# A change to a kernel

A Trainium2 kernel in Tile. Each change is traced through the code before it is run; then its result is given, and at the end why.

## The inputs

From the reference program:

~~~python
D_MODEL = 1024
BATCH = 1
SEQ = 1024
DEPTH = 1
HEAD_DIM = 64
FOX_HEADS = 8
NSA_HEADS = 8
NSA_KV_GROUPS = 2
NSA_REP = NSA_HEADS // NSA_KV_GROUPS
CMP_BLOCK = 32
CMP_STRIDE = 16
CMP_HIDDEN = 256
SLC_BLOCK = 64
SLC_TOPK = 16
WINDOW = 512
Q_BLOCK = 128
REL_BUCKETS = 32
REL_MAX_DIST = 128
D_FF = 4 * D_MODEL
RMS_EPS = 1e-6
NEG_INF = -1e30
FORCED_SCORE = 1e4
SCALE = HEAD_DIM ** -0.5
FOX_W = FOX_HEADS * HEAD_DIM
NSA_W = NSA_HEADS * HEAD_DIM
KV_W = NSA_KV_GROUPS * HEAD_DIM
IN_SPLITS = (FOX_W, FOX_W, FOX_W, FOX_HEADS,
             NSA_W, KV_W, KV_W, KV_W, KV_W, KV_W, KV_W, 3 * NSA_HEADS,
             D_MODEL, D_MODEL)
IN_WIDTH = sum(IN_SPLITS)
kernel_name = "hybrid_fox_nsa_gated_block"
_drawn_inputs = setup_inputs
def setup_inputs(seed: int = 0) -> dict:
    key = jax.random.key(seed)
    ks = jax.random.split(key, 20)
    def w(k, shape, fan_in):
        return jax.random.normal(k, shape, jnp.float32) * fan_in ** -0.5
    def gain(k, shape):
        return 1.0 + 0.05 * jax.random.normal(k, shape, jnp.float32)
    nrm = lambda k, shape: jax.random.normal(k, shape, jnp.float32)
    L = DEPTH
    return {
        "x": nrm(ks[0], (BATCH, SEQ, D_MODEL)),
        "rel_bias_table": 0.5 * nrm(ks[1], (REL_BUCKETS, NSA_HEADS)),
        "g_attn": gain(ks[2], (L, D_MODEL)),
        "w_in": w(ks[3], (L, D_MODEL, IN_WIDTH), D_MODEL),
        "b_forget": 3.0 + 0.5 * nrm(ks[4], (L, FOX_HEADS)),
        "cmp_pe_k": 0.5 * nrm(ks[5], (L, CMP_BLOCK, HEAD_DIM)),
        "cmp_w1_k": w(ks[6], (L, CMP_BLOCK * HEAD_DIM, CMP_HIDDEN), CMP_BLOCK * HEAD_DIM),
        "cmp_w2_k": w(ks[7], (L, CMP_HIDDEN, HEAD_DIM), CMP_HIDDEN),
        "cmp_pe_v": 0.5 * nrm(ks[8], (L, CMP_BLOCK, HEAD_DIM)),
        "cmp_w1_v": w(ks[9], (L, CMP_BLOCK * HEAD_DIM, CMP_HIDDEN), CMP_BLOCK * HEAD_DIM),
        "cmp_w2_v": w(ks[10], (L, CMP_HIDDEN, HEAD_DIM), CMP_HIDDEN),
        "w_br_fox": w(ks[11], (L, FOX_W, D_MODEL), FOX_W),
        "w_br_nsa": w(ks[12], (L, NSA_W, D_MODEL), NSA_W),
        "w_out": w(ks[13], (L, D_MODEL, D_MODEL), D_MODEL),
        "g_mlp": gain(ks[14], (L, D_MODEL)),
        "w_ff1": w(ks[15], (L, D_MODEL, D_FF), D_MODEL),
        "w_ff2": w(ks[16], (L, D_FF, D_MODEL), D_FF),
        "g_final": gain(ks[17], (D_MODEL,)),
    }
def setup_inputs(seed=0):
    import zlib
    import numpy as np
    out = dict(_drawn_inputs(seed))
    spreads = {}
    factors = {'g_attn': 3.498, 'cmp_pe_k': 7.772}
    for name, (base, spread) in spreads.items():
        noise = np.random.default_rng([zlib.crc32(name.encode()), seed]).standard_normal(out[name].shape)
        drawn = base * np.exp(spread * noise) if base else spread * noise
        out[name] = __import__('jax').numpy.asarray(drawn.astype(out[name].dtype))
    for name, factor in factors.items():
        out[name] = (out[name] * factor).astype(out[name].dtype)
    return out
~~~

## The kernel

This version passes the check below. Parts that the changes do not touch are left out, as marked.

~~~python
import math
from contextlib import ExitStack, nullcontext
import numpy as np
import concourse.bass as bass
import concourse.tile as tile
from concourse import mybir
from concourse.masks import make_identity
F32 = mybir.dt.float32
FR = mybir.dt.float32r
BF = mybir.dt.bfloat16
AF = mybir.ActivationFunctionType
OP = mybir.AluOpType
PSUM = bass.MemoryType.PSUM
DRAM = bass.MemoryType.DRAM
P = 128
T = 1024
D = 1024
NT = 8
H = 512
HD = 64
NH = 8
# ... lines 22 to 24 left out
CPAD = 64
# ... lines 26 to 47 left out
def ap(t, off, dims):
    return bass.AP(tensor=t.tensor, offset=t.offset + off, ap=dims)
class Steps:
    def __init__(self):
        self.steps, self.late, self.ws = [], [], []
    def add(self, cost, fn, w=None):
        if w is not None:
            self.ws.append((len(self.steps), w))
        self.steps.append((cost, fn))
        if cost:
            for e in self.late:
                e[0] -= cost
            while self.late and self.late[0][0] <= 0:
                _, c, f, w = self.late.pop(0)
                self.add(c, f, w)
    def after(self, wait, cost, fn, w=None):
        if self.late:
            wait = max(wait, self.late[-1][0])
        self.late.append([wait, cost, fn, w])
# ... lines 67 to 75 left out
    out, i, j, ca, cb = [], 0, 0, 0, 0
# ... lines 77 to 87 left out
    for _, f in steps:
        f()
MM = 216.0
TR = 108.0
class Kernel:
# ... lines 93 to 96 left out
    def pools(self):
        tc, ctx = self.tc, self.ctx
        self.cp = ctx.enter_context(tc.tile_pool(name="const", bufs=1))
        self.small = ctx.enter_context(tc.tile_pool(name="small", bufs=2))
        self.dp = ctx.enter_context(tc.tile_pool(name="dram", bufs=1, space=DRAM))
        self.ps = ctx.enter_context(tc.tile_pool(name="ps", bufs=1, space=PSUM))
        self.wp = ctx.enter_context(tc.tile_pool(name="wp", bufs=2))
        self.big = ctx.enter_context(tc.tile_pool(name="big", bufs=4))
        self.accs = self.ps.tile([P, H], F32, tag="A", bufs=1, name="accs")
        self.an = 0
    def psS(self, name):
        return self.ps.tile([P, H], F32, tag="S", bufs=3, name=name)
    def psT(self, name):
        return self.ps.tile([P, H], F32, tag="T", bufs=2, name=name)
    def psA(self, name):
        self.an ^= 1
        return self.accs[:, self.an * 256:self.an * 256 + 256]
    def psP(self, name):
        return self.ps.tile([P, H], F32, tag="Pj", bufs=2, name=name)
    def mm(self, *a, **k):
        self.last = self.nc.tensor.matmul(*a, **k)
    def tr(self, *a, **k):
        self.last = self.nc.tensor.transpose(*a, **k)
    def wadd(self, parts, name, shape=(8, P), pool=None, gates=False, now=False):
        self.wq.append((parts, name, shape, pool, gates))
        if now:
            self.place(len(self.wq) - 1)
        return len(self.wq) - 1
# ... lines 125 to 130 left out
        for _, w in sorted(st.ws):
# ... lines 132 to 160 left out
    RAW, SPL = 2, 3
    early = {}
    wcap = 3
    VT, VTN = 2, 3
    def wget(self, w):
        n = self.wpos[w]
        self.wload(n + 1)
        self.wsplit(n)
        self.wload(n + self.RAW)
        self.wsplit(n + 1)
        self.wload(n + 1 + self.RAW)
        return self.wdone[n]
# ... lines 173 to 194 left out
        rows = tmp.tile([32, P], F32, tag="ot", bufs=3, name="rows")
        nc.sync.dma_start(rows[0:16], a["cmp_pe_k"].rearrange("l (t s) d -> (l t) (s d)", s=2))
        nc.sync.dma_start(rows[16:32], a["cmp_pe_v"].rearrange("l (t s) d -> (l t) (s d)", s=2))
        pt = self.psA("rowsT")
# ... lines 199 to 223 left out
        return self.big.tile([P, 8, H], dtype, tag="big", name=name)
# ... lines 225 to 229 left out
    def turn_tile(self, y, half, j, name, psf=None):
        nc = self.nc
        hi, lo = self.hT[half]
# ... lines 233 to 241 left out
    def proj(self, st, n, half, name, done, psf=None, parts=1):
        nc = self.nc
        box = {}
        w_ = H // parts
        def part(q, i):
            hi, lo = self.wget(n)
            if q == 0 and i == 0:
                box["ps"] = (psf or self.psP)(f"{name}_{half}")
            c = slice(q * w_, q * w_ + w_)
            hh, hl = self.hT[half]
            mm = [(w, h, k) for w, h in ((lo, hh), (hi, hl), (hi, hh)) for k in range(8)]
            for m in range(4 * i, 4 * i + 4):
                w, h, k = mm[m]
                self.mm(box["ps"][:, c], w[:, k, :], h[:, k, c], start=m == 0, stop=m == 23)
            if q == parts - 1 and i == 5:
                done(box["ps"])
# ... lines 258 to 261 left out
    def proj_half(self, st, n, half, name, done, psf=None):
# ... lines 263 to 269 left out
        one = self.small.tile([P, 1], F32, tag="ss", name="warm")
# ... lines 271 to 283 left out
        for _ in range(self.WARM):
# ... lines 285 to 287 left out
        gb = fp.tile([P, T], F32, tag="cb", bufs=1, name="g_attn_b")
# ... lines 289 to 291 left out
        self.wgate = self.wp.tile([P, 8, P], FR, tag="wh", bufs=self.SPL, name="wh_g")
# ... lines 293 to 327 left out
        q0, q1 = split(qs[0], self.AT0), split(qs[1], self.AT1_)
# ... lines 329 to 343 left out
        box = {}
# ... lines 345 to 366 left out
                self.gate = cp.tile([P, NT, 24], F32, name="gate")
# ... lines 368 to 402 left out
            on = self.att.tile([8, T], F32, tag="cb", bufs=1, name="on")
# ... lines 404 to 416 left out
        first = lambda: self.tc.high_priority(offset=self.PRIO)
# ... lines 418 to 425 left out
        for half in range(2):
# ... lines 427 to 435 left out
        pt = self.psA("rel")
# ... lines 437 to 441 left out
        self.farb = self.cp.tile([P, NH], F32, name="farb")
        nc.vector.tensor_copy(self.farb, pf[:, 0:NH])
        u = fp.tile([8, 2048], F32, tag="V", bufs=2, name="u")
# ... lines 445 to 453 left out
        self.w_d = self.dp.tile([8, 32, 768], F32, name="w_d")
# ... lines 455 to 462 left out
        self.y_d = self.dp.tile([8, 16, 128], F32, name="y_d")
        nc.sync.dma_start(self.y_d, y)
    def q_pair(self, st, c0, name, out, bufs, psf=None):
        nc = self.nc
        n = self.wadd([(None, self.wcols(c0))], name)
        def done(half, ps):
            if half == 0:
                out["q"] = [self.att.tile([P, T], FR, tag="Q", bufs=bufs, name=f"Q{name}_{j}") for j in range(2)]
            c = slice(half * H, half * H + H)
            for j, q in enumerate(out["q"]):
                own = slice(64 * j, 64 * j + 64)
                oth = slice(64 - 64 * j, 128 - 64 * j)
                nc.scalar.activation(q[own, c], ps[own], AF.Copy, scale=-SCALE)
                nc.vector.scalar_tensor_tensor(q[oth, c], ps[own], -SCALE, q[own, c].bitcast(F32),
                                               OP.mult, OP.subtract)
        for half in range(2):
            self.proj_half(st, n, half, name, lambda ps, half=half: done(half, ps), psf)
    def k_pair(self, st, parts, name, alloc, late=None):
        nc = self.nc
        n = self.wadd(parts, name)
        box = {}
        def done(half, ps):
            if half == 0:
                box["k"] = alloc()
            c = slice(half * H, half * H + H)
            for j, (kk, ll) in enumerate(box["k"]):
                own = slice(64 * j, 64 * j + 64)
                oth = slice(64 - 64 * j, 128 - 64 * j)
                nc.scalar.copy(kk[own, c], ps[own])
                nc.scalar.copy(kk[oth, c], ps[own])
                nc.vector.tensor_sub(ll[own, c], ps[own], kk[own, c].bitcast(F32))
                nc.gpsimd.tensor_scalar(ll[oth, c], ll[own, c].bitcast(F32), 1.0, 1.0, op0=OP.mult, op1=OP.mult)
        for half in range(2):
# ... lines 496 to 502 left out
    def v_pair(self, st, parts, name, out, bufs, psf=None, pool=None):
        nc = self.nc
        n = self.wadd(parts, name, pool=pool)
        box = {}
        def done(half, ps):
            if half == 0:
                out["v"] = self.att.tile([P, NT, 2, P], FR, tag="V", bufs=bufs, name=f"V{name}")
            vt = self.att.tile([P, H], F32, tag="vt", bufs=self.VT, name=f"vt{name}{half}")
            nc.scalar.copy(vt, ps)
            box[half] = vt
# ... lines 513 to 521 left out
        for half in range(2):
# ... lines 523 to 527 left out
    def compress(self, st, c0, w1, w2, pecol, name, last):
        nc = self.nc
        n = self.wadd([(None, self.wcols(c0))], name)
        ns = [self.wadd([(None, w1[r * 512:r * 512 + 512, :].rearrange("(t p) j -> p t j", p=P))],
                        f"w1{name}{r}", shape=(4, 256)) for r in range(4)]
        box = {}
        def done(half, ps):
            if half == 0:
                box["eb"] = self.att.tile([P, 2, T], F32, tag="K", bufs=4, name=f"e_{name}")
                box["e"] = box["eb"][:, 0].rearrange("p (g m) -> p g m", g=2)
            pv = ps.rearrange("p (m s) -> p m s", s=2)
            for g in range(2):
                for s in range(2):
                    nc.scalar.copy(box["e"][64 * s:64 * s + 64, g, half * 256:half * 256 + 256],
                                   pv[64 * g:64 * g + 64, :, s])
# ... lines 543 to 585 left out
        for half in range(2):
            self.proj_half(st, n, half, name, lambda ps, half=half: done(half, ps))
        s1 = st[-1]
        s1.after(0, 0, lambda: blocks(0))
        for r in range(4):
            s1.after(s1.wait() + self.CW[0], 12 * 110, lambda r=r: mats(r), ns[r])
        s1.after(s1.wait() + self.CW[1], 2 * TR, turn)
        s1.after(s1.wait() + self.CW[1], 8 * 60, lambda: last(*box["hw"]))
# ... lines 594 to 596 left out
        self.vcmp = cp.tile([P, 2, P], FR, name="vcmp")
# ... lines 598 to 628 left out
        def done(half, ps):
            s = self.att.tile([P, H], F32, tag="vt", bufs=self.VT, name=f"sg{c0}_{f}{half}")
            nc.scalar.activation(s, ps, AF.Tanh, scale=0.5)
            nc.gpsimd.tensor_scalar(s, s, 0.5, 0.5, op0=OP.mult, op1=OP.add)
            nc.sync.dma_start(dst[f * P:(f + 1) * P, half * H:(half + 1) * H], s)
        for half in range(2):
# ... lines 635 to 644 left out
    def scores(self, steps, qf, kf, i, off, spans, name, done, diag=False):
# ... lines 646 to 649 left out
        def piece(pj):
# ... lines 651 to 654 left out
            last = diag and e == n
# ... lines 656 to 659 left out
            for si, (s0, s1, grp, bias, dst) in enumerate(spans):
                lo, hi = max(s0, c), min(s1, e)
# ... lines 662 to 672 left out
    def softmax(self, p, nm, name, gate=None):
        nc, sp = self.nc, self.small
        den = sp.tile([P, 1], F32, tag="den", bufs=8, name=f"den{name}")
        nc.scalar.activation(p, p, AF.Exp, bias=nm, scale=-1.0, accum_out=den)
        r = sp.tile([P, 1], F32, tag="rd", bufs=8, name=f"rd{name}")
        nc.vector.reciprocal(r, den)
        nc.gpsimd.tensor_scalar(p, p, r, 1.0 if gate is None else gate, op0=OP.mult, op1=OP.mult)
    def turn(self, blocks, dst, name, fold=None):
        nc = self.nc
        pt = self.psT(f"pt{name}")
# ... lines 683 to 685 left out
        th, tl = dst
        if fold is not None:
            up, dn = th[0:HD, fold], th[HD:P, fold]
            nc.scalar.copy(up, pt[0:HD, fold])
            nc.vector.tensor_sub(dn, pt[0:HD, fold], up.bitcast(F32))
            rest = slice(0, fold.start) if fold.start else slice(fold.stop, n)
            if rest.start == rest.stop:
                return
            src, th, tl = pt[:, rest], th[:, rest], tl[:, rest]
        else:
            src = pt[:, 0:n]
        if len(th.shape) == 3:
# ... lines 698 to 716 stand in the diff
    def row_tile(self, g, name):
# ... lines 718 to 724 stand in the diff
        state = {"first": True}
        def turn(c):
            blocks, alloc, uses, *fold = chunks[c]
            tiles = alloc()
            b = blocks()
            self.turn(b, tiles[0], f"{acc_name}_{c}", *fold)
# ... lines 731 to 745 stand in the diff
        for c in range(nch + 2):
            if c < nch:
                steps.append((4 * TR, lambda c=c: turn(c)))
            if c >= 2:
                steps.append((4 * 109, lambda c=c: mats(c - 2)))
        return steps
    def fox_unit(self, h, g, qf, kf, vf):
        nc = self.nc
        j = h % 2
        rows, s1 = {}, []
        def load_bias():
            if g == self.gorder[0]:
                self.cb = self.att.tile([P, T], F32, tag="cb", bufs=1, name=f"cb{h}")
# ... lines 759 to 761 left out
        for x, i in enumerate((2 * g, 2 * g + 1)):
            n = P * (i + 1)
            nm = f"f{h}_{i}"
            def dst(x=x, nm=nm):
# ... lines 766 to 772 left out
        chunks = []
        a = 2 * g
        def pt():
            th, tl = self.pt_tile(f"f{h}_{g}")
            return (th, tl), th, tl
        def dg():
            dh, dl = self.diag[self.dn % len(self.diag)]
            self.dn += 1
            return (dh[:, P:H], dl[:, P:H]), dh, dl
        for t in range(0, a, 2):
            chunks.append((lambda t=t: [blk(0, t), blk(1, t), blk(0, t + 1), blk(1, t + 1)], pt,
                           lambda b, t=t: [(v(t), b[1][:, 0:256], b[2][:, 0:256], 256),
                                           (v(t + 1), b[1][:, 256:512], b[2][:, 256:512], 256)]))
        chunks.append((lambda: [blk(1, a + 1), blk(0, a), blk(1, a)], dg,
# ... lines 787 to 793 stand in the diff
        for d in range(n):
            t = pool.tile([P, 2, H], FR, tag=f"diag{d}", bufs=1, name=f"diag{len(zs)}{d}")
            for z in zs:
                for x in range(2):
# ... lines 798 to 908 stand in the diff
                        [(start[min(u, len(units))], 1, cum[k]) for k, u in holds])
        def rate():
            done, lo, hi = cum[self.fed], 0.0, 1e9
            for t, kind, c in bounds:
                slope = (c - done) / max(t - self.att_ns, 500.0)
                if kind == 0 and c > done:
                    if slope > hi:
                        return hi
                    lo = max(lo, slope)
                elif kind == 1 and c >= done and t > self.att_ns:
                    if slope < lo:
                        return lo
                    hi = min(hi, slope)
            return lo
        def free():
            return self.fed < min([len(feed)] + [k for k, u in holds if self.unit < u])
        trail = []
# ... lines 926 to 931 stand in the diff
                with self.tc.issue_after(trail[0][1]):
                    feed[self.fed - 1][1]()
# ... lines 934 to 942 stand in the diff
                self.owed += c * rate()
                while free() and self.owed >= 0.5 * (cum[self.fed + 1] - cum[self.fed]):
                    one()
        prev, mark = [], 0.0
        for self.unit, (s1, s2, k) in enumerate(units + [([], [], len(feed))]):
            while self.fed < k:
                one()
            if self.unit in calls:
                calls[self.unit]()
            while prev and free() and self.att_ns + cum[self.fed] - mark < (self.LAT if self.unit > 1 else self.LAT1):
                one()
            both = interleave(s1, prev, self.LEAD)
            at = max([i for i, x in enumerate(both) if any(x is y for y in s1)], default=-1) + 1
            emit(both[:at])
            mark = self.att_ns + cum[self.fed]
# ... lines 958 to 963 stand in the diff
    def attention(self):
        nc, tc, a = self.nc, self.tc, self.a
        self.of_d = self.dp.tile([512, T], F32, name="of_d")
        self.on_d = self.dp.tile([512, T], F32, name="on_d")
        self.ga_d = self.dp.tile([D, T], F32, name="ga_d")
        self.gb_d = self.dp.tile([D, T], F32, name="gb_d")
        def fox_qkv(st, p):
# ... lines 971 to 975 left out
            psf = self.psS if len(st) == 4 else None
# ... lines 977 to 984 left out
        pairs = [fox_qkv(qs4, 0)]
        for st in qs4:
            self.commit(st)
        gl = [(O_GA, f, self.ga_d) for f in range(8)] + [(O_GB, f, self.gb_d) for f in range(8)]
        dl, holds = [0], []
# ... lines 990 to 997 left out
        f0, f2, kvs, qs = Steps(), Steps(), [{}, {}], []
        two = lambda g, c0, c1: [(slice(0, HD), self.wcols(c0 + g * HD, HD)),
                                 (slice(HD, P), self.wcols(c1 + g * HD, HD))]
        def nsa_k(st, g, late=None):
# ... lines 1002 to 1012 left out
        def nsa_v(st, g):
            self.v_pair((st,), two(g, O_VS, O_VW), f"nv{g}", kvs[g], 2)
        def nsa_q(st, p):
            out = {}
            self.q_pair((st,), O_NQ + p * P, f"nq{p}", out, 4, None if p else self.psS)
            qs.append(out)
        nsa_k(f0, 0)
        nsa_q(f0, 0)
        nsa_v(f0, 0)
# ... lines 1022 to 1044 stand in the diff
        while gl:
            self.branch_gate((fa, fb), *gl.pop(0))
        f2.flush()
        base = len(f2.steps)
        f2.ws += [(base + i, w) for i, w in fa.ws]
        f2.steps += fa.steps
        f2.add(0, self.load_of)
# ... lines 1052 to 1066 stand in the diff
            self.att = fp
            self.phase_a([st.steps for st in qs4])
            self.make_diag(fp, 1, (0,))
            with tc.issue_after(self.turned[1]), tc.issue_after(self.last.ins):
                u = self.rel_tables()
            for q, st in enumerate(qs4[2:]):
                if q:
                    with tc.issue_after(self.logs):
# ... lines 1075 to 1079 left out
            units = []
            for h in range(NH):
                o, j = pairs[h // 2], h % 2
                for g in self.gorder:
                    units.append((*self.fox_unit(h, g, lambda o=o, j=j: o["q"][j], lambda o=o, j=j: o["k"][j],
                                                 lambda o=o: o["v"]), dl[h // 2]))
# ... lines 1086 to 1104 stand in the diff
                tail += f2.steps[k][0]
            self.attend(units, f2.steps[:k], holds2, {self.ON3: lambda: self.load_on((3,))})
            run(f2.steps[k:])
    NGATE = 6
    DM = 8000.0
# ... lines 1110 to 1156 stand in the diff
            nc.vector.tensor_mul(sg, ps, sg)
            nc.sync.dma_start(self.ga_d[f * P:(f + 1) * P, half * H:(half + 1) * H], sg)
        box = {}
        def stage(f, half):
            if f < self.FST:
                sg = self.att.tile([P, H], F32, tag="vt", bufs=self.VT, name=f"msf{f}{half}")
            else:
                if not box:
                    box["t"] = self.att.tile([P, 4, H], F32, tag="V", bufs=2, name="msf")
                sg = box["t"][:, 2 * (f % 2) + half]
            nc.sync.dma_start(sg, self.ga_d[f * P:(f + 1) * P, half * H:(half + 1) * H])
            return sg
        self.branch(st, self.a["w_br_fox"], stage, "f", lambda: self.of, done)
    def load_of(self):
        self.of = [self.big_tile(f"of{half}") for half in range(2)]
        self.load_o(self.of, self.of_d, range(4), "of")
    def merge(self):
# ... lines 1174 to 1178 left out
        xp = self.o4 = self.ctx.enter_context(tc.tile_pool(name="o4", bufs=8))
        box = {}
        mrg = [None, None]
        st = Steps()
        def done(f, half, ps, sg):
            sg, pf = sg
            nc.vector.tensor_mul(sg, ps, sg)
            nc.vector.tensor_add(sg, sg, pf)
            if mrg[half] is None:
                mrg[half] = (hx_tile(f"mh{half}") if half else self.big_tile("mh0"), hx_tile(f"ml{half}"))
            th, tl = (t[:, f] for t in mrg[half])
            nc.scalar.copy(th, sg)
            nc.vector.tensor_sub(tl, sg, th.bitcast(F32))
        def stage(f, half):
            if f < 2:
                if not box:
                    box["t"] = self.big_tile("msn", F32)
                c = 4 * f + 2 * half
                t = box["t"][:, c:c + 2]
            else:
                t = xp.tile([P, 2, H], F32, tag="o", name=f"msn{f}{half}")
            for x, d in enumerate((self.gb_d, self.ga_d)):
                nc.sync.dma_start(t[:, x], d[f * P:(f + 1) * P, half * H:(half + 1) * H])
            return t[:, 0], t[:, 1]
# ... lines 1203 to 1205 left out
        for r, blocks in enumerate(self.WO):
# ... lines 1207 to 1216 left out
        def wpart(acc, xx, w, k0, t, first, last):
            hi, lo = self.wget(w)
# ... lines 1219 to 1240 left out
            def part(n, i):
                u, ch = blocks[n]
                mine = [x for x in range(8) if blocks[x][1] == ch]
                first, last = n == mine[0], n == mine[-1]
                if first:
                    wide = (i < 2, ch == 1, ch == 0)[r]
                    acc[ch, i] = (self.psS if wide else self.psP)(f"wo{r}{ch}{i}")
                th, j = divmod(i, 4)
                wpart(acc[ch, i], mrg[th], wo[r, u, ch], 2 * u, slice(j * P, j * P + P), first, last)
                if last:
                    x1_done(i, ch, acc[ch, i])
# ... lines 1252 to 1259 left out
        V = self.hv = {}
# ... lines 1261 to 1265 left out
        def dest(key, j, alloc, whole=False):
# ... lines 1267 to 1325 left out
        done, self.defer = self.defer, None
# ... lines 1327 to 1332 left out
    WO = ([(u, ch) for ch in range(2) for u in range(4)],
# ... lines 1334 to 1339 left out
    LEADU = 4
# ... lines 1341 to 1370 left out
        hi = self.wp.tile([P, n, P], FR, tag="wh", bufs=self.SPL, name=f"w1h{u}{g}")
        lo = self.wp.tile([P, n, P], FR, tag="wl", bufs=self.SPL, name=f"w1l{u}{g}")
# ... lines 1373 to 1379 left out
            p, q = (self.wp.tile([P, 8, P], F32, tag="wr", bufs=self.RAW, name=f"ss{x}_{u}") for x in range(2))
# ... lines 1381 to 1424 left out
        def act(c, src=None):
            nc.scalar.activation(c, c if src is None else src, AF.Relu)
            nc.scalar.activation(c, c, AF.Square)
        def add(n, bank):
            self.added = nc.vector.tensor_add(U[n], U[bank], U[n]).ins
            act(U[n])
# ... lines 1431 to 1447 left out
            add_to("s1", nc.vector.tensor_add, "h21", "h22")
            add_to("s2", nc.vector.tensor_sub, "s1", "h11")
# ... lines 1450 to 1455 left out
        order = [(u, i) for u in range(self.LEADU) for i in range(2, 7)]
# ... lines 1457 to 1471 left out
    G = 4
# ... lines 1473 to 1477 left out
        W, ops, banks, box = {}, {}, {}, {"n": 0}
# ... lines 1479 to 1531 left out
        one = [self.psS, self.psS, self.psS, self.psX]
        two = [self.psT, self.psT, self.psP, self.psP]
# ... lines 1534 to 1595 left out
            x = self.wp.tile([P, D], F32, tag=tag, bufs=self.RAW if tag == "wr" else self.SPL, name=f"x2_{i}")
# ... lines 1597 to 1639 left out
def host_arrays(inputs):
    arrays = {}
    for name in _INS:
        a = np.ascontiguousarray(inputs[name])
        if name in _ONE_LAYER:
            a = a.reshape(a.shape[1:])
        arrays[name] = a
    arrays["onehot"] = bucket_onehot()
    return arrays
# ... lines 1649 to 1655 stand in the diff
        aps[name] = nc.dram_tensor(f"in_{name}_dram", a.shape, mybir.dt.from_np(a.dtype),
                                   kind="ExternalInput").ap()
    out = nc.dram_tensor("out_0_dram", (T, D), F32, kind="ExternalOutput").ap()
    with tile.TileContext(nc, schedule_with_timeline_sim=True) as tc:
        build(tc, aps, out)
    r = _run(nc, [arrays], core_ids=[0])
    return r.results[0]["out_0_dram"].reshape(1, T, D)
~~~

## The check

Each version is built for the chip and then run in the instruction-level simulator with its race detector on. The run must end, and the outputs must be finite and agree with the reference within bounds. A version can fail by a data race, a semaphore race, a deadlock, NaN or inf, wrong values, a read of memory that it has not written, or a refusal by the build. The simulator fills memory that was never written with NaN and refuses most reads of bytes that still belong to an earlier tile. Tile gives a tile its slot at its first write; tiles of one tag take their slots in the order in which the code first writes them, while other ready work may be reordered; a deadlock over slots is found when the kernel is built.

## Change 1, to the kernel above

~~~diff
--- before.py
+++ after.py
@@ -698,19 +698,22 @@
             src = src.rearrange("p (a b) -> p a b", b=th.shape[2])
         nc.scalar.copy(th, src)
         nc.vector.tensor_sub(tl, src, th.bitcast(F32))
-    def finish(self, pa, dst, j, q0, name):
-        nc = self.nc
-        own = slice(64 * j, 64 * j + 64)
-        oth = slice(64 - 64 * j, 128 - 64 * j)
+    def finish(self, pa, js, dst, q0, name):
+        nc = self.nc
         t = self.att.tile([P, 256], F32, tag="ot", bufs=3, name=f"ot{name}")
-        nc.scalar.copy(t[own], pa[oth])
-        nc.vector.tensor_add(t[own], pa[own], t[own])
+        for n, j in enumerate(js):
+            own = slice(64 * j, 64 * j + 64)
+            oth = slice(64 - 64 * j, 128 - 64 * j)
+            c = slice(256 * n, 256 * n + 256)
+            nc.scalar.copy(t[own], pa[oth, c])
+            nc.vector.tensor_add(t[own], pa[own, c], t[own])
+        rows = slice(64 * js[0], 64 * js[-1] + 64)
         if dst is not None:
-            nc.sync.dma_start(dst[:, q0:q0 + 256], t[own])
+            nc.sync.dma_start(dst[:, q0:q0 + 256], t[rows])
             return
         on, c = self.on[q0 // H], slice(q0 % H, q0 % H + 256)
-        nc.scalar.copy(on[own, 3, c], t[own])
-        nc.vector.tensor_sub(on[own, 7, c], t[own], on[own, 3, c].bitcast(F32))
+        nc.scalar.copy(on[rows, 3, c], t[rows])
+        nc.vector.tensor_sub(on[rows, 7, c], t[rows], on[rows, 3, c].bitcast(F32))
     def pt_tile(self, name):
         t = self.att.tile([P, 2, H], FR, tag="PT", bufs=3, name=f"PT{name}")
         return t[:, 0], t[:, 1]
@@ -718,7 +721,7 @@
         if g < 2:
             return self.att.tile([P, H], F32, tag="P0", bufs=2, name=name)
         return self.att.tile([P, T], F32, tag="P1", bufs=2, name=name)
-    def pv(self, chunks, acc_name, done):
+    def pv(self, chunks, acc_name, done, whole=False):
         nc = self.nc
         box = {}
         nch = len(chunks)
@@ -731,15 +734,16 @@
             box[c] = tiles
         def mats(c):
             if state["first"]:
-                box["acc"] = self.psA("acc" + acc_name)
+                box["acc"] = self.accs if whole else self.psA("acc" + acc_name)
             us = chunks[c][2](box[c])
             acc = box["acc"]
             for x, (w, th, tl, n) in enumerate(us):
                 end = c == nch - 1 and x == len(us) - 1
+                o = n(acc) if callable(n) else acc[:, 0:n]
                 if tl is not None:
-                    self.mm(acc[:, 0:n], w, tl, start=state["first"], stop=False)
+                    self.mm(o, w, tl, start=state["first"], stop=False)
                     state["first"] = False
-                self.mm(acc[:, 0:n], w, th, start=False, stop=end)
+                self.mm(o, w, th, start=False, stop=end)
             if c == nch - 1:
                 done(acc)
         steps = []
@@ -787,7 +791,7 @@
                        lambda b: [(v(a + 1), b[1][:, 0:256], b[2][:, 0:256], 256),
                                   (v(a), b[1][:, 256:512], b[2][:, 256:512], 256)]))
         dst = self.of_d[h * HD:(h + 1) * HD, :]
-        s2 = self.pv(chunks, f"f{h}_{g}", lambda acc: self.finish(acc, dst, j, g * 256, f"f{h}_{g}"))
+        s2 = self.pv(chunks, f"f{h}_{g}", lambda acc: self.finish(acc, (j,), dst, g * 256, f"f{h}_{g}"))
         return s1, s2
     def make_diag(self, pool, n, zs):
         self.diag, self.dn = [], 0
@@ -798,111 +802,108 @@
                     self.nc.gpsimd.tensor_scalar(t[:, x, z * P:(z + 1) * P], self.zero, 1.0, 1.0,
                                                  op0=OP.mult, op1=OP.mult)
             self.diag.append((t[:, 0], t[:, 1]))
-    def nsa_unit(self, h, g, qf, ksf, kwf, vf):
-        nc = self.nc
-        j, g_ = h % 2, h // 4
+    def nsa_unit(self, p, g, qf, ksf, kwf, vf):
+        nc = self.nc
+        g_ = p // 2
         rows, s1 = {}, []
+        a, b = 2 * g, 2 * g + 1
         def load_bias():
-            if g == self.order(h)[0]:
-                self.ww = self.att.tile([P, 640], F32, tag="ww", bufs=2, name=f"ww{h}")
-                for x in range(4):
-                    nc.sync.dma_start(self.ww[32 * x:32 * x + 32],
-                                      ap(self.w_d, h * 32 * 768 + 127 - 32 * x, [[767, 32], [1, 640]]))
-            rows["ww"] = self.ww
+            if g == self.order(p)[0]:
+                self.wc = self.att.tile([P, 2, 120], F32, tag="wcmp", bufs=2, name=f"wcmp{p}")
+                for x in range(8):
+                    nc.sync.dma_start(self.wc[16 * x:16 * x + 16],
+                                      ap(self.y_d, p * 4096 + 7 - x, [[128, 16], [2048, 2], [1, 120]]))
+                self.ww = []
+                for j in range(2):
+                    w = self.att.tile([P, 640], F32, tag="ww", bufs=3, name=f"ww{2 * p + j}")
+                    for x in range(4):
+                        nc.sync.dma_start(w[32 * x:32 * x + 32],
+                                          ap(self.w_d, (2 * p + j) * 32 * 768 + 127 - 32 * x, [[767, 32], [1, 640]]))
+                    self.ww.append(w)
+            rows["ww"], rows["wc"] = self.ww, self.wc
+        def row(kind, j, x, w, tag, nm):
+            if (kind, j, x) not in rows:
+                rows[kind, j, x] = self.att.tile([P, w], F32, tag=tag, bufs=2, name=nm)
+            return rows[kind, j, x]
         s1.append((0, load_bias))
-        a, b = 2 * g, 2 * g + 1
-        for x, i in enumerate((a, b)):
-            n = P * (i + 1)
-            nm = f"n{h}_{i}"
-            gt = lambda br, i=i: self.gate[:, i, 3 * h + br:3 * h + br + 1]
-            t0 = max(0, i - 4)
-            nw = P * (i + 1 - t0)
-            def dp(x=x, nm=nm):
-                if ("p", x) not in rows:
-                    rows["p", x] = self.row_tile(g, "p" + nm)
-                return rows["p", x]
-            def dw(x=x, nm=nm):
-                if ("w", x) not in rows:
-                    rows["w", x] = (self.att.tile([P, CPAD + 512], F32, tag="W0", bufs=2, name="w" + nm) if g < 2
-                                    else self.att.tile([P, CPAD + 640], F32, tag="W1", bufs=2, name="w" + nm))
-                return rows["w", x]
-            near = max(0, n - 2 * P)
-            spans = [(0, CPAD, "c", lambda i=i: self.wcmp[:, h, 56 - 8 * i:56 - 8 * i + CPAD],
-                      lambda dw=dw: dw()[:, 0:CPAD])]
-            if near:
-                spans.append((CPAD, CPAD + near, "s",
-                              lambda near=near: self.farb[:, h:h + 1].to_broadcast([P, near]), dp))
-            spans.append((CPAD + near, CPAD + n, "s", lambda n=n, near=near: rows["ww"][:, 640 - (n - near):640],
-                          lambda dp=dp, near=near: dp()[:, near:]))
-            def slc_done(m, x=x, n=n, nm=nm, gt=gt):
-                self.softmax(rows["w", x][:, 0:CPAD], m["c"], nm + "c", gt(0))
-                self.softmax(rows["p", x][:, 0:n], m["s"], nm + "s", gt(1))
-            self.scores(s1, qf, ksf, i, 0, spans, nm, slc_done)
-            self.scores(s1, qf, kwf, i, t0 * P,
-                        [(0, nw, "w", lambda nw=nw: rows["ww"][:, 640 - nw:640], lambda dw=dw: dw()[:, CPAD:])],
-                        nm + "w",
-                        lambda m, x=x, nw=nw, nm=nm, gt=gt: self.softmax(rows["w", x][:, CPAD:CPAD + nw], m["w"],
-                                                                         nm + "w", gt(2)))
-        sb = lambda x, t: rows["p", x][:, t * P:(t + 1) * P]
-        def wb(x, t):
+        for j in range(2):
+            h = 2 * p + j
+            for x, i in enumerate((a, b)):
+                n = P * (i + 1)
+                nm = f"n{h}_{i}"
+                gt = lambda br, i=i, h=h: self.gate[:, i, 3 * h + br:3 * h + br + 1]
+                t0 = max(0, i - 4)
+                nw = P * (i + 1 - t0)
+                big = g > 1
+                pw = P * ((3, 4), (7, 8))[big][x]
+                ww_ = CPAD + P * ((3, 4), (5, 5))[big][x]
+                dp = lambda j=j, x=x, pw=pw, nm=nm, big=big: row("p", j, x, pw, f"P{int(big)}{x}", "p" + nm)
+                dw = lambda j=j, x=x, w=ww_, nm=nm, big=big: row("w", j, x, w, f"W{int(big)}{x}", "w" + nm)
+                near = max(0, n - 2 * P)
+                spans = [(0, CPAD, "c", lambda i=i, j=j: rows["wc"][:, j, 56 - 8 * i:56 - 8 * i + CPAD],
+                          lambda dw=dw: dw()[:, 0:CPAD])]
+                if near:
+                    spans.append((CPAD, CPAD + near, "s",
+                                  lambda near=near, h=h: self.farb[:, h:h + 1].to_broadcast([P, near]), dp))
+                spans.append((CPAD + near, CPAD + n, "s",
+                              lambda n=n, near=near, j=j: rows["ww"][j][:, 640 - (n - near):640],
+                              lambda dp=dp, near=near: dp()[:, near:]))
+                def slc_done(m, j=j, x=x, n=n, nm=nm, gt=gt):
+                    self.softmax(rows["w", j, x][:, 0:CPAD], m["c"], nm + "c", gt(0))
+                    self.softmax(rows["p", j, x][:, 0:n], m["s"], nm + "s", gt(1))
+                q = lambda j=j: qf(j)
+                self.scores(s1, q, ksf, i, 0, spans, nm, slc_done)
+                self.scores(s1, q, kwf, i, t0 * P,
+                            [(0, nw, "w", lambda nw=nw, j=j: rows["ww"][j][:, 640 - nw:640],
+                              lambda dw=dw: dw()[:, CPAD:])], nm + "w",
+                            lambda m, j=j, x=x, nw=nw, nm=nm, gt=gt: self.softmax(
+                                rows["w", j, x][:, CPAD:CPAD + nw], m["w"], nm + "w", gt(2)))
+        sb = lambda j, x, t: rows["p", j, x][:, t * P:(t + 1) * P]
+        def wb(j, x, t):
             t0 = max(0, a + x - 4)
-            return rows["w", x][:, CPAD + (t - t0) * P:CPAD + (t - t0 + 1) * P]
-        cb = lambda x: rows["w", x][:, 0:P]
+            return rows["w", j, x][:, CPAD + (t - t0) * P:CPAD + (t - t0 + 1) * P]
+        cb = lambda j, x: rows["w", j, x][:, 0:P]
         vs = lambda t: vf()[:, t, 0, :]
         vw = lambda t: vf()[:, t, 1, :]
-        pairs = [(lambda t=t: vs(t), lambda t=t: [sb(0, t), sb(1, t)]) for t in range(0, a + 1)]
-        pairs += [(lambda t=t: vw(t), lambda t=t: [wb(0, t), wb(1, t)]) for t in range(max(0, a - 3), a + 1)]
-        pairs += [(lambda: self.vcmp[:, g_, :], lambda: [cb(0), cb(1)])]
-        single = a >= 4
+        four = [(0, 0), (0, 1), (1, 0), (1, 1)]
+        of = lambda x: (lambda acc: acc.rearrange("p (j x q) -> p j x q", j=2, x=2)[:, :, x])
+        two = lambda t: t.rearrange("p (j q) -> p j q", j=2)
+        def pt(nb):
+            th, tl = self.pt_tile(f"n{p}_{g}")
+            return (th[:, 0:nb], tl[:, 0:nb]), th, tl
         chunks = []
-        def pt(nb):
-            th, tl = self.pt_tile(f"n{h}_{g}")
-            return (th[:, 0:nb], tl[:, 0:nb]), th, tl
-        def dg():
-            dh, dl = self.diag[self.dn % len(self.diag)]
-            self.dn += 1
-            dv = lambda t: t.rearrange("p (a b) -> p a b", b=P)[:, 1::2, :]
-            return (dv(dh), dv(dl)), dh, dl
-        x = 0
-        while x < len(pairs) or single:
-            two = pairs[x:x + 2]
-            x += len(two)
-            one = len(two) < 2 and single
-            if one:
-                single = False
-            nb = len(two) * 256 + (P if one else 0)
-            fold = slice(256 * len(two) - 256, 256 * len(two)) if x == len(pairs) and two else None
-            def blocks(two=two, one=one):
-                r = [y for t in two for y in t[1]()]
-                return r + ([wb(0, a - 4)] if one else [])
-            def uses(bx, two=two, one=one, fold=fold):
-                r = []
-                for y, t in enumerate(two):
-                    c = slice(256 * y, 256 * y + 256)
-                    r.append((t[0](), bx[1][:, c], None if c == fold else bx[2][:, c], 256))
-                if one:
-                    c = slice(256 * len(two), 256 * len(two) + P)
-                    r.append((vw(a - 4), bx[1][:, c], bx[2][:, c], P))
-                return r
-            chunks.append((blocks, lambda nb=nb: pt(nb), uses, fold))
-        chunks.append((lambda: [sb(1, b), wb(1, b)], dg,
-                       lambda bx: [(vs(b), bx[1][:, 0:256], bx[2][:, 0:256], 256),
-                                   (vw(b), bx[1][:, 256:512], bx[2][:, 256:512], 256)]))
-        dst = self.on_d[h * HD:(h + 1) * HD, :] if h < NH - 1 else None
-        s2 = self.pv(chunks, f"n{h}_{g}", lambda acc: self.finish(acc, dst, j, g * 256, f"n{h}_{g}"))
+        for t in range(a + 1):
+            chunks.append((lambda t=t: [sb(j, x, t) for j, x in four], lambda: pt(H),
+                           lambda bx, t=t: [(vs(t), bx[1], bx[2], H)]))
+        for t in range(max(0, a - 3), a + 1):
+            chunks.append((lambda t=t: [wb(j, x, t) for j, x in four], lambda: pt(H),
+                           lambda bx, t=t: [(vw(t), bx[1], bx[2], H)]))
+        chunks.append((lambda: [cb(j, x) for j, x in four], lambda: pt(H),
+                       lambda bx: [(self.vcmp[:, g_, :], bx[1], None, H)], slice(0, H)))
+        if a >= 4:
+            chunks.append((lambda: [wb(j, 0, a - 4) for j in range(2)], lambda: pt(256),
+                           lambda bx: [(vw(a - 4), two(bx[1][:, 0:256]), two(bx[2][:, 0:256]), of(0))]))
+        chunks.append((lambda: [sb(0, 1, b), sb(1, 1, b), wb(0, 1, b), wb(1, 1, b)], lambda: pt(H),
+                       lambda bx: [(vs(b), two(bx[1][:, 0:256]), two(bx[2][:, 0:256]), of(1)),
+                                   (vw(b), two(bx[1][:, 256:H]), two(bx[2][:, 256:H]), of(1))]))
+        dst = None if (p, g) in self.KEEP else self.on_d[p * P:(p + 1) * P, :]
+        s2 = self.pv(chunks, f"n{p}_{g}", lambda acc: self.finish(acc, (0, 1), dst, g * 256, f"n{p}_{g}"), True)
         return s1, s2
+    KEEP = (3, 2), (3, 1)
     gorder = (3, 0, 2, 1)
     gorder4 = (0, 3, 2, 1)
-    def order(self, h):
-        return self.gorder4 if h == 4 else self.gorder
+    def order(self, p):
+        return self.gorder4 if p == 2 else self.gorder
     LAT = 2000.0
     def attend(self, units, feed, holds=(), calls={}):
         cum = [0.0]
         for c, _ in feed:
             cum.append(cum[-1] + c)
         start = [0.0]
+        wt = [(id(e), self.WS) for u in units for e in u[0]] + [(id(e), self.WV) for u in units for e in u[1]]
+        wt = dict(wt)
         for u in units:
-            start.append(start[-1] + sum(c for c, _ in u[0]) + sum(c for c, _ in u[1]))
+            start.append(start[-1] + self.WS * sum(c for c, _ in u[0]) + self.WV * sum(c for c, _ in u[1]))
         marks = [(start[v], u[2]) for v, u in enumerate(units)] + [(start[-1], len(feed))]
         self.fed, self.att_ns, self.owed = 0, 0.0, 0.0
         bounds = sorted([(max(t - self.DM * (k < len(feed)), 0.0), 0, cum[k]) for t, k in marks] +
@@ -926,6 +927,10 @@
         def one():
             self.owed -= cum[self.fed + 1] - cum[self.fed]
             self.fed += 1
+            if self.STATIC:
+                with self.tc.issue_after(self.last.ins):
+                    feed[self.fed - 1][1]()
+                return
             while len(trail) > 1 and trail[1][0] <= self.att_ns - self.SLACK:
                 trail.pop(0)
             if trail and trail[0][0] <= self.att_ns - self.SLACK:
@@ -934,9 +939,12 @@
             else:
                 feed[self.fed - 1][1]()
         def emit(steps):
-            for c, f in steps:
-                with self.tc.high_priority(offset=self.PRIO):
+            for e in steps:
+                c, f = e
+                with self.tc.high_priority(offset=self.PRIO), (
+                        self.tc.issue_after(self.last.ins) if self.STATIC else nullcontext()):
                     f()
+                c *= wt[id(e)]
                 self.att_ns += c
                 if c:
                     trail.append((self.att_ns, self.last.ins))
@@ -958,6 +966,8 @@
             emit(both[at:])
             prev = s2
     LAT1 = 8000.0
+    STATIC = False
+    WS, WV = 1.0, 1.0
     LEAD = 1.5
     PRIO = 1000
     SLACK = 5000.0
@@ -1022,23 +1032,22 @@
         self.commit(f0)
         nsa_q(f2, 1)
         f2.flush()
-        due, holds2 = [0] * 8 + [len(f2.steps)] * 8, []
+        due, holds2 = [0] * 4 + [len(f2.steps)] * 4, []
         while len(gl) > self.NGATE:
             self.branch_gate((f2,), *gl.pop(0))
         nsa_v(f2, 1)
         nsa_q(f2, 2)
         f2.flush()
         late = []
-        holds2.append((len(f2.steps), 15))
+        holds2.append((len(f2.steps), 7))
         nsa_k(f2, 1, late)
         f2.flush()
         for g in self.gorder4:
             due.append(late[g > 1])
-        due += [late[1]] * 4
-        holds2.append((late[0] - 1, 16))
+        holds2.append((late[0] - 1, 8))
         nsa_q(f2, 3)
         f2.flush()
-        due += [len(f2.steps)] * 8
+        due += [len(f2.steps)] * 4
         while len(gl) > 2:
             self.branch_gate((f2,), *gl.pop(0))
         fa, fb = Steps(), Steps()
@@ -1052,15 +1061,15 @@
         base = len(f2.steps)
         f2.ws += [(base + i, w) for i, w in fb.ws]
         f2.steps += fb.steps
-        holds2.append((len(f2.steps), 17))
+        holds2.append((len(f2.steps), 9))
         f2.add(0, lambda: self.load_on((0, 1)))
-        due[28] = len(f2.steps)
+        due[14] = len(f2.steps)
         base = len(f2.steps)
         self.branch_fox(f2)
         at = base + self.ON2
         f2.ws = [(i + (i >= at), w) for i, w in f2.ws]
         f2.steps.insert(at, (0, lambda: self.load_on((2,))))
-        holds2.append((at, 25))
+        holds2.append((at, 13))
         self.commit(f2)
         self.commit(f2)
         with tc.tile_pool(name="fox", bufs=2) as fp:
@@ -1086,19 +1095,15 @@
             self.attend(units, f1.steps, holds)
         with tc.tile_pool(name="nsa", bufs=2) as np_:
             self.att, self.VT = np_, self.VTN
-            self.make_diag(np_, 1, (0, 2))
-            self.wcmp = np_.tile([P, NH, 120], F32, tag="wcmp", bufs=1, name="wcmp")
-            for x in range(8):
-                nc.sync.dma_start(self.wcmp[16 * x:16 * x + 16],
-                                  ap(self.y_d, 7 - x, [[128, 16], [2048, NH], [1, 120]]))
             run(f0.steps)
             units = []
-            for h in range(NH):
-                o, j, kv = qs[h // 2], h % 2, kvs[h // 4]
-                for g in self.order(h):
-                    units.append((*self.nsa_unit(h, g, lambda o=o, j=j: o["q"][j], lambda kv=kv: kv["ks"],
-                                                 lambda kv=kv: kv["kw"], lambda kv=kv: kv["v"]),
-                                  due[4 * h + self.order(h).index(g)]))
+            for p in range(NH // 2):
+                o, kv = qs[p], kvs[p // 2]
+                for g in self.order(p):
+                    units.append((*self.nsa_unit(p, g, lambda j, o=o: o["q"][j], lambda kv=kv: kv["ks"],
+                                                 lambda kv=kv: kv["kw"], lambda kv=kv: kv["v"]), due[len(units)]))
+            self.WS, self.WV = 1.0, 1.0
+            self.STATIC = True
             tail, k = 0.0, len(f2.steps)
             while tail < self.LEAVE:
                 k -= 1
@@ -1110,47 +1115,49 @@
     CW = 3000, 2000
     LEAVE = 7000.0
     ON2 = 24
-    ON3 = 31
+    ON3 = 15
     FST = 6
     def load_o(self, tiles, src, js, name):
         nc = self.nc
         for j in js:
-            r = slice(0, HD if name == "on" and j == 3 else P)
             for half, t in enumerate(tiles):
+                c = slice(0, H)
+                if name == "on" and j == 3:
+                    c = (slice(0, 256), slice(256, H))[half]
                 raw = self.att.tile([P, H], F32, tag="vt", bufs=self.VT, name=f"or{name}{half}{j}")
-                nc.sync.dma_start(raw[r], src[j * P:j * P + r.stop, half * H:(half + 1) * H])
-                nc.scalar.copy(t[r, j], raw[r])
-                nc.gpsimd.tensor_sub(t[r, 4 + j], raw[r], t[r, j].bitcast(F32))
+                nc.sync.dma_start(raw[:, c], src[j * P:(j + 1) * P, half * H + c.start:half * H + c.stop])
+                nc.scalar.copy(t[:, j, c], raw[:, c])
+                nc.gpsimd.tensor_sub(t[:, 4 + j, c], raw[:, c], t[:, j, c].bitcast(F32))
     def load_on(self, js):
         if 0 in js:
             self.on = [self.big_tile(f"on{half}") for half in range(2)]
         self.load_o(self.on, self.on_d, js, "on")
     def branch(self, st, wa, stage, name, of, done, wide=False):
         nc = self.nc
-        for f2 in range(4):
-            n = self.wadd([(None, wa[:, f2 * 256:f2 * 256 + 256].rearrange("(k p) c -> p k c", p=P))],
-                          f"br{name}{f2}", shape=(4, 256))
-            for fx in range(2):
-                for half in range(2):
-                    f = 2 * f2 + fx
-                    box = {}
-                    def part(i, f=f, fx=fx, half=half, n=n, box=box):
-                        hi, lo = self.wget(n)
-                        if i == 0:
-                            box["sg"] = stage(f, half)
-                            psf = self.psS if wide and (2 * f + half) % 5 > 1 else self.psP
-                            box["ps"] = psf(f"br{name}{f}{half}")
-                        o = of()[half]
-                        mm = [(w, k + d) for ks in ((0, 1, 2), (3,)) for w, d in ((lo, 0), (hi, 4), (hi, 0))
-                              for k in ks]
-                        for m in range(6 * i, 6 * i + 6):
-                            w, k = mm[m]
-                            self.mm(box["ps"], w[:, k % 4, fx * P:(fx + 1) * P], o[:, k],
-                                             start=m == 0, stop=m == 11)
-                        if i == 1:
-                            done(f, half, box["ps"], box["sg"])
-                    for i in range(2):
-                        st.add(6 * MM, lambda i=i, part=part: part(i), n)
+        ns = [self.wadd([(None, wa[:, f2 * 256:f2 * 256 + 256].rearrange("(k p) c -> p k c", p=P))],
+                        f"br{name}{f2}", shape=(4, 256)) for f2 in range(4)]
+        order = [(f, half) for f in range(8) for half in range(2)]
+        if wide:
+            order = [(f, half) for half in (1, 0) for f in range(4)] + [(f, half) for f in range(4, 8) for half in (1, 0)]
+        for x, (f, half) in enumerate(order):
+            n, fx, box = ns[f // 2], f % 2, {}
+            def part(i, f=f, fx=fx, half=half, n=n, box=box, x=x):
+                hi, lo = self.wget(n)
+                if i == 0:
+                    box["sg"] = stage(f, half)
+                    psf = self.psS if wide and x % 5 > 1 else self.psP
+                    box["ps"] = psf(f"br{name}{f}{half}")
+                o = of()[half]
+                mm = [(w, k + d) for ks in ((0, 1, 2), (3,)) for w, d in ((lo, 0), (hi, 4), (hi, 0))
+                      for k in ks]
+                for m in range(6 * i, 6 * i + 6):
+                    w, k = mm[m]
+                    self.mm(box["ps"], w[:, k % 4, fx * P:(fx + 1) * P], o[:, k],
+                                     start=m == 0, stop=m == 11)
+                if i == 1:
+                    done(f, half, box["ps"], box["sg"])
+            for i in range(2):
+                st.add(6 * MM, lambda i=i, part=part: part(i), n)
     def branch_fox(self, st):
         nc = self.nc
         def done(f, half, ps, sg):
@@ -1649,7 +1656,7 @@
 def kernel(**inputs):
     import concourse.bacc as _bacc
     from concourse.bass_utils import run_bass_kernel_spmd as _run
-    nc = _bacc.Bacc("TRN2", target_bir_lowering=False, num_devices=1)
+    nc = _bacc.Bacc("TRN2", target_bir_lowering=False, num_devices=1, dynamic_dma_scratch_size=256)
     arrays, aps = {}, {}
     for name, a in host_arrays(inputs).items():
         arrays[f"in_{name}_dram"] = a
~~~

### Trace

1. Hunks in order.
 - `finish`: takes `js`, one `ot` tile [128, 256] for one or two heads; PSUM columns `256*n`.
 - `pv`: `whole` takes all 512 columns of bank `accs`; `n` may be a callable giving a strided output.
 - `fox_unit`: passes `(j,)`.
 - `nsa_unit`: a head pair per unit; tags `P00 P01 P10 P11 W00 W01 W10 W11`, bufs 2; `ww` bufs 3; `wcmp` [128, 2, 120] bufs 2; `diag` gone here.
 - `KEEP`, `order(p)`; `attend`: weights `wt`; `STATIC` puts `issue_after(self.last.ins)` round every feed step and every attention step.
 - `attention`: `due`, `holds2` and `ON3` halved; `STATIC = True` for NSA.
 - `load_o`: quarter columns for `j == 3`. `branch`: new order when `wide`. `kernel`: `dynamic_dma_scratch_size=256`.

2. `finish` with `js=(0,1)`. j=0: own 0:64, oth 64:128, c 0:256. j=1: own 64:128, oth 0:64, c 256:512. Both halves of `t` are written before `t[rows]` with rows 0:128 is read. For fox, js=(1,) gives rows 64:128 and c 0:256 on a 256-wide `pa`. Each add has one PSUM input. Sound.

3. Does the bank's accumulation hold? The first matmul of a unit is `vs(0)` with `tl`, n=512, `start=True`, covering all columns. Every later one has `start=False`, the strided ones included. `of(1)` gives [128, 2, 128] at columns 128:256 and 384:512, the x=1 blocks under the order (j, x); the moving operand `two(...)` has the same shape. The Trainium skill says an unflagged matmul adds where the bit is set, and all bits were set by the first write. The group is right.

4. `cb` chunk: fold `slice(0,512)`, so `up` is th[0:64, 0:512] and `dn` is th[64:128]. `rest` is slice(512, n); with four blocks n should be 512 (the line is left out), so it returns. `tl` is None and never read. Rows 64:128 of `pt` hold window weights and are not used. Closed.

5. Widths. g=3: x=0 n=896 against 7*128, x=1 1024 against 8*128. g=1: 384 and 512 against 3 and 4 blocks. Windows: g=2, i=4, nw=640 against five blocks; g=1, nw 384 and 512. `wb(j,0,a-4)` for a=4 has t0=0, offset 64. For x=1 t0=a-3, which the chunk range starts at. All in bounds.

6. Space, bytes per partition. P tags: 2*(1536+2048+3584+4096)=22528 against 12288, +10240. W tags: 2*(1792+2304+2816+2816)=19456 against 10240, +9216. `ww` +2560, `wcmp` 1920 against 3840, -1920, `diag` -4096. Sum +16000. The scratch argument, if it replaces the 16 KiB carveout the skill gives, frees 16384-256=16128. Growth is covered; the printed DMAs are issued from `nc.sync`, which writes no SBUF descriptor ring.

7. `KEEP`: p=3 runs g 3,0,2,1. g=3 (columns 768:1024) and g=0 (0:256) go to `on_d`; `load_o` reads c 0:256 of half 0 and 256:512 of half 1, exactly those. g=2 writes `on[1]` columns 0:256, g=1 `on[0]` columns 256:512. `ON3 = 15`: s2 of unit 13 was emitted in unit 14. Hold 9 follows s2 of unit 7, hold 13 follows s2 of unit 11. Each quarter is written once.

8. `branch`, wide: f 0..3 of half 1, then of half 0, goes back to `ns[0]` after `ns[1]`. `wget` of the second weight splits the third, so three splits are live, and `SPL` is 3. That fits; `mrg` tiles are allocated on first use of a half.

9. Slots under `STATIC`. Each step's PE instructions now get an edge to the last PE instruction of the step before, so PE issue follows program order step by step. Can an earlier PE step need a slot that only a later PE step frees? PT, bufs 3: turn 0, 1, 2, then mats 0 before turn 3. It fits.

10. Row tags: a unit takes both buffers of each tag of its size class (j=0 and j=1). In `gorder` 3,0,2,1 neighbours differ in class, so s2 of unit u is emitted, during unit u+1, before unit u+2 asks for the slots. But `order(2)` is `gorder4` = 0,3,2,1. Unit 7 is p=1, g=1 (small) and unit 8 is p=2, g=0 (small). Units 9 and 10 are g=3 and g=2, both big.

11. Unit 8 beside s2 of unit 7. The first score piece of unit 8 has span `c`, whose destination `dw()` is a `W00` tile. Both `W00` slots belong to unit 7 (j=0, j=1, x=0). Unit 7 has a=2 and chunks sb 0..2, wb 0..2, cb, last: eight. `cb(j, x)` reads `W00` in chunk 6, so the slots free only after the transposes of turn 6, about eleventh of the 16 larger s2 steps.

12. `psS` has bufs=3. Unit 8's pieces in order: j0 x0 selected (W00, P00), j0 x0 window (W00), j0 x1 selected (W01, P01), j0 x1 window (W01). `W01` is held until unit 7's last chunk. None of the three first S tiles can be evacuated fully before turn 6. The fourth score matmul finds no S slot, and PE may not pass it.

13. Does the emission put turn 6 before that fourth piece? `interleave(s1, prev, self.LEAD)` has its body left out. By columns the fourth piece starts after (192+128+320)/1792 = 36% of s1. Turn 6 lies near 65% of prev. `at` is the end of s1 in `both`, with the rest of prev after it, which points to s1 leading by 1.5; even with prev leading by 1.5, 54% is short of 65%. A balance by absolute cost puts unit 8's small pieces still earlier. Only an interleave that drains prev first would avoid it.

14. Units 9 and 10 repeat it: the first piece of g=2 needs `W10` of g=3, read last in chunk 12 of 14 (`wb(j, 0, a - 4)`), while three S tiles fill after roughly two score calls.

15. Why did the old order survive? The old h == 4 had the same neighbours, but without the edge PE could take the previous unit's transposes, which use tag T, while a score matmul lacked a slot. The edge removes that freedom, and no added buffer replaces it.

16. Weighing: data flow, accumulation, bounds and space hold. The slot cycle at unit 8 is met on every schedule for any interleave that mixes the two lists: score matmul waits for S, S for the evacuation, the evacuation for `W00`, `W00` for a transpose ordered behind the matmul. The expected result is a deadlock found when the kernel is built; the hidden interleave body is the remaining doubt.

Verdict before the run: it deadlocks (chance of passing: 35 in 100).

### Result

The version deadlocked.

~~~text
DeadlockException: Deadlock detected!
Tile msf_9710 (needed by I-9711, InstDMACopy from kernel.py::1174) is waiting for a slot of tag 'V' of pool 'nsa' (bufs=2); all of that tag's slots are held by Vnv0_4191, Vnv1_6473.
Tile ww7_8286 (needed by I-8287, InstDMACopy from kernel.py::820) is waiting for a slot of tag 'ww' of pool 'nsa' (bufs=3); all of that tag's slots are held by ww4_6935, ww5_6940, ww6_8281.
Tile wh_g3872_3_7369 (needed by I-7371, InstTensorCopy from kernel.py::158) is waiting for a slot of tag 'wh' of pool 'wp' (bufs=3); all of that tag's slots are held by wh_g3872_2_7099, wh_nk1_6612, wh_nq3_6852.
Tile wr_g3872_5_7373 (needed by I-7374, InstDMACopy from kernel.py::140) is waiting for a slot of tag 'wr' of pool 'wp' (bufs=2); all of that tag's slots are held by wr_g3872_3_6856, wr_g3872_4_7103.
Tile wn4_0_6958 (needed by I-6959, InstCustomDveAnt from kernel.py::665) is waiting for a slot of tag 'W00' of pool 'nsa' (bufs=2); all of that tag's slots are held by wn2_2_6545, wn3_2_6712.
Tile sn4_1w_0_7048 (needed by I-7049, InstMatmult from kernel.py::117) is waiting for a slot of tag 'S' of pool 'ps' (bufs=3); all of that tag's slots are held by sn4_0_0_6954, sn4_0w_0_6993, sn4_1_0_7015.
If the tiles on a line above must be live at the same time, raise bufs= for their tag or give some of them another tag.
  line 1666, in kernel: with tile.TileContext(nc, schedule_with_timeline_sim=True) as tc:
~~~

## Trying a fix

Steps 10 to 12 found it: `wn4_0` of unit 8 waits for `W00`, held by unit 7's `wn2_2` and `wn3_2`, while `sn4_1w_0` finds no `S` slot. Alternating size classes at `p == 2` also removes step 14's repeat without adding buffers.

~~~diff
--- before.py
+++ after.py
@@ -892,5 +892,5 @@
     KEEP = (3, 2), (3, 1)
     gorder = (3, 0, 2, 1)
-    gorder4 = (0, 3, 2, 1)
+    gorder4 = (3, 0, 2, 1)
     def order(self, p):
         return self.gorder4 if p == 2 else self.gorder
~~~

Every neighbouring pair of units now differs in size class, so a unit's row slots are released by transposes emitted before the next unit of that class. The `due` loop follows the same tuple, and space is unchanged. Unit 8 now needs `late[1]`, likely both key halves, before it starts; unit 7's scores are already emitted then. Feed pacing, or a later cycle that this deadlock hid, remains the main risk. Chance of passing: 66 in 100.

The patched version passed the check.

The run confirms that a different unit order builds, with the `STATIC` edge and the slot counts kept; it was not run on a chip. That `late[1]` stands for both key halves was a guess at left-out lines. The patch cures the fault. It gives up the small first unit at p=2, which had to wait only for `late[0]`. `gorder4` now equals `gorder`, so `order(p)` no longer needs its branch.

## Why change 1 failed

A slot's release must not be ordered behind its waiter. The rule comes from the code and the message. The message shows holders and waiters, not the edge: that is `issue_after(self.last.ins)` in `emit`, under `STATIC = True`. Before the change the same small neighbours met at h == 4, without the edge; that its absence is what protected them was not run.

On a chip. The build stops while the instructions are being ordered, so no program exists and nothing reaches a chip.

The trace in hindsight. Steps 10 to 12 decided it and hold; recounts agree: 640 of 1792 columns, turn 6 eleventh of 16 steps, +16000 bytes.

Step 13, "Only an interleave that drains prev first would avoid it", is false: at unit 8 it is likely enough to emit the first 11 of the 16 steps before the fourth score matmul, and the 13th (turn 7, which frees `W01`) before the sixth. Step 16, "for any interleave that mixes the two lists", fails likewise: a mix with prev leading by about 2 or more would likely escape there, since 11/16 of prev against 640/1792 of s1 is a ratio of about 1.9.

Step 13 rested on the left-out `interleave` body; the result settles that doubt for this version. Step 14's second cycle, g=3 followed by g=2, was not reached, and the patched version has no such neighbours. Step 15's reason was not run.

To carry over. When a change pins TensorE to program order and one unit fills every slot of a tag, list the units in order, with the seams between groups, and check that no two overlapping neighbours share a tag whose release is emitted after the waiter has used up the PSUM slots.
